# A change to a kernel

A Trainium2 kernel in Tile. Each change is traced through the code before it is run; then its result is given, and at the end why.

## The inputs

From the reference program:

~~~python
D_MODEL = 2048
BATCH = 1
SEQ = 512
DEPTH = 1
DEC_BATCH = 8
DEC_SEQ = 1
PAST_LEN = 4096
PAGE_SIZE = 128
MIX_DIM = D_MODEL
CONV_DIM = MIX_DIM // 2
CONV_GROUPS = 16
CONV_WIDTH = 3
GLA_HEADS = 4
GLA_V_DIM = MIX_DIM - CONV_DIM
GLA_QK_DIM = GLA_V_DIM // 2
GLA_DK = GLA_QK_DIM // GLA_HEADS
GLA_DV = GLA_V_DIM // GLA_HEADS
GATE_RANK = 16
GATE_TAU = 16.0
GLA_CHUNK = 64
D_FF = 5632
EPS = 1e-6
_S1 = CONV_DIM
_S2 = _S1 + CONV_DIM
_S3 = _S2 + CONV_DIM
_S4 = _S3 + GLA_QK_DIM
_S5 = _S4 + GLA_QK_DIM
_S6 = _S5 + GLA_V_DIM
_S7 = _S6 + GLA_V_DIM
IN_COLS = _S7 + GATE_RANK
kernel_name = "hybrid_shortconv_gla_convffn_step"
_drawn_inputs = setup_inputs
def setup_inputs(seed: int = 0) -> dict:
    key = jax.random.key(seed)
    ks = jax.random.split(key, 20)
    nrm = jax.random.normal
    f32 = jnp.float32
    return {
        "x_prompt": nrm(ks[0], (BATCH, SEQ, D_MODEL), f32),
        "x_sample": nrm(ks[1], (DEC_BATCH, DEC_SEQ, D_MODEL), f32),
        "state_conv": nrm(ks[2], (DEPTH, DEC_BATCH, CONV_WIDTH - 1, CONV_DIM), f32),
        "state_gla": 0.5 * nrm(ks[3], (DEPTH, DEC_BATCH, GLA_HEADS, GLA_DK, GLA_DV), f32),
        "state_ffn_conv": nrm(ks[4], (DEPTH, DEC_BATCH, CONV_WIDTH - 1, D_FF), f32),
        "norm_mix_g": 1.0 + 0.02 * nrm(ks[5], (DEPTH, D_MODEL), f32),
        "w_in": nrm(ks[6], (DEPTH, D_MODEL, IN_COLS), f32) * D_MODEL ** -0.5,
        "conv_w": nrm(ks[7], (DEPTH, CONV_WIDTH, CONV_DIM), f32) * CONV_WIDTH ** -0.5,
        "gate_w2": nrm(ks[8], (DEPTH, GATE_RANK, GLA_QK_DIM), f32) * GATE_RANK ** -0.5,
        "gate_b": 0.1 * nrm(ks[9], (DEPTH, GLA_QK_DIM), f32),
        "gla_norm_g": 1.0 + 0.02 * nrm(ks[10], (DEPTH, GLA_V_DIM), f32),
        "w_out": nrm(ks[11], (DEPTH, MIX_DIM, D_MODEL), f32) * MIX_DIM ** -0.5,
        "norm_ffn_g": 1.0 + 0.02 * nrm(ks[12], (DEPTH, D_MODEL), f32),
        "w_up": nrm(ks[13], (DEPTH, D_MODEL, 2 * D_FF), f32) * D_MODEL ** -0.5,
        "ffn_conv_w": nrm(ks[14], (DEPTH, CONV_WIDTH, D_FF), f32) * CONV_WIDTH ** -0.5,
        "ffn_conv_b": 0.02 * nrm(ks[15], (DEPTH, D_FF), f32),
        "w_down": nrm(ks[16], (DEPTH, D_FF, D_MODEL), f32) * D_FF ** -0.5,
        "final_norm_g": 1.0 + 0.02 * nrm(ks[17], (D_MODEL,), f32),
    }
def setup_inputs(seed=0):
    import zlib
    import numpy as np
    out = dict(_drawn_inputs(seed))
    spreads = {}
    factors = {'gla_norm_g': 8.0, 'norm_ffn_g': 2.92, 'ffn_conv_b': 6.702, 'final_norm_g': 2.827}
    for name, (base, spread) in spreads.items():
        noise = np.random.default_rng([zlib.crc32(name.encode()), seed]).standard_normal(out[name].shape)
        drawn = base * np.exp(spread * noise) if base else spread * noise
        out[name] = __import__('jax').numpy.asarray(drawn.astype(out[name].dtype))
    for name, factor in factors.items():
        out[name] = (out[name] * factor).astype(out[name].dtype)
    return out
~~~

## The kernel

This version passes the check below. Parts that the changes do not touch are left out, as marked.

~~~python
from collections import deque
from contextlib import ExitStack
import concourse.bass as bass
import concourse.tile as tile
from concourse import mybir
from concourse.masks import make_identity
from concourse._compat import with_exitstack
F32 = mybir.dt.float32
F32R = mybir.dt.float32r
U8 = mybir.dt.uint8
AF = mybir.ActivationFunctionType
ALU = mybir.AluOpType
PSUM = bass.MemoryType.PSUM
DRAM = bass.MemoryType.DRAM
P = 128
D = 2048
KD = D // P
NP = 512
NS = 8
T = NP + NS
HT = T // 2
NH = 4
DV = 256
# ... lines 24 to 38 left out
):
    nc = tc.nc
    x_prompt = x_prompt[0]
    x_sample = x_sample[:, 0, :]
    w_in, w_out, w_up, w_down = w_in[0], w_out[0], w_up[0], w_down[0]
    cp = ctx.enter_context(tc.tile_pool(name="consts", bufs=1))
    wp = ctx.enter_context(tc.tile_pool(name="weights", bufs=3))
    tp = ctx.enter_context(tc.tile_pool(name="tmp", bufs=8))
# ... lines 47 to 74 left out
    def tmp():
        return tp.tile([P, T], F32, tag="t", name="t")
    def two(ap):
        return ap.rearrange("p (a b) -> p a b", a=2)
    def load(w, k0, nk, c0, ncol):
        raw = wp.tile([P, 1024], F32, tag="raw", name="raw")[:, : nk * ncol]
# ... lines 81 to 90 left out
        nc.vector.tensor_tensor(lo, raw, hi.bitcast(F32), op=ALU.subtract)
# ... lines 92 to 97 left out
    def split(src, hi, lo, scale=None):
        if scale is None:
            nc.scalar.activation(hi, src, AF.Copy)
            nc.vector.tensor_tensor(lo, src, hi.bitcast(F32), op=ALU.subtract)
        else:
            nc.scalar.activation(hi, src, AF.Copy, scale=scale)
            nc.vector.scalar_tensor_tensor(
                lo, src, scale, hi.bitcast(F32), op0=ALU.mult, op1=ALU.subtract
            )
    def halves(t):
        return t[:, :HT], t[:, HT:T]
    def mm3(outs, lhs, acts, first, last):
        wh, wl = lhs
        xh, xl = acts
        for i, (w, x) in enumerate(((wh, xh), (wl, xh), (wh, xl))):
            for o, xx in zip(outs, x):
                nc.tensor.matmul(o, w, xx, start=first and i == 0, stop=last and i == 2)
    soon, queue, extra = deque(), deque(), deque()
    def tick():
        if soon:
            soon.popleft()()
            return
        while queue:
# ... lines 121 to 123 left out
            except StopIteration:
                queue.popleft()
# ... lines 126 to 130 left out
    def span(ps, w, acts, k0, pk0, nk, nkt):
        outs = [x[:, :HT] for x in ps]
        for k in range(k0, k0 + nk):
            mm3(outs, (w[0][:, k - pk0, :], w[1][:, k - pk0, :]), acts[k], k == 0, k == nkt - 1)
    def group(w, c0, acts, ws=None):
        ps = new_mm()
        ws = ws or [piece(w, k0, 8, c0, P) for k0 in (0, 8)]
        for k0 in range(0, KD, 4):
            span(ps, ws[k0 // 8], acts, k0, k0 // 8 * 8, 4, KD)
            tick()
        if extra:
            step = InOrder(nc.gpsimd.engine, nc.sync.engine).after_all()
            if next(extra[0], extra) is extra:
                extra.popleft()
            step()
        return ps
    idn = cp.tile([P, P], F32, name="idn")
    make_identity(nc, idn)
    ones = cp.tile([P, P], F32, name="ones")
    nc.vector.memset(ones, 1.0)
    eps_t = cp.tile([P, 1], F32, name="eps_t")
# ... lines 152 to 163 left out
    for k in range(KD):
        if k < KD // 2:
# ... lines 166 to 168 left out
            xa.append([(halves(x)[k % 2], halves(y)[k % 2]) for x, y in zip(b11, b12)])
        else:
            xw[0, k], xw[1, k] = pair_tiles(bigA, f"x{k}")
            xa.append([halves(xw[i, k]) for i in range(2)])
    xT_d = dp.tile([KD, P, T], F32, name="xT_d")
    x1_d = dp.tile([KD, P, T], F32, name="x1_d")
    o_d = dp.tile([NH * 2, P, T], F32, name="o_d")
    g_d = [dp.tile([7, 2, 4, P, HT], F32, name=f"g_d{c}") for c in range(2)]
    t_d = dp.tile([3, 3, P, T], F32, name="t_d")
    mt_d = dp.tile([4, 4, P, T], F32, name="mt_d")
    v_d = dp.tile([NH, NS, DV], F32, name="v_d")
    par = cp.tile([P, 68], F32, name="par")
    parf = cp.tile([P, 176], F32, name="parf")
# ... lines 182 to 188 stand in the diff
    fcw, fcb = parf[:, 0 : 3 * NF], parf[:, 3 * NF : 4 * NF]
    def ptt(out, a, b, op):
        nc.gpsimd.tensor_tensor(out, a, b, op=op)
    def newton(r, v, t, eng):
        eng.tensor_tensor(t, r, r, op=ALU.mult)
# ... lines 194 to 202 left out
    masks = {}
    idn8 = cp.tile([P, P], U8, name="idn8")
    def make_masks(mkp):
        nc.gpsimd.tensor_copy(idn8, idn)
        for s in LEVELS:
            mf = mkp.tile([P, P], F32, tag="mf", name="mf", bufs=2)
            nb = P // (2 * s)
            nc.gpsimd.memset(mf, 1.0)
            m3 = mf.rearrange("p (n h s) -> p n h s", n=nb, h=2)
            nc.gpsimd.memset(m3[:, :, 0, :], 0.0)
            nc.gpsimd.affine_select(
                out=m3[:, :, 1, :], in_=m3[:, :, 1, :], compare_op=ALU.is_ge, fill=0.0,
                base=0, pattern=[[-2 * s, nb], [0, s]], channel_multiplier=1,
            )
            nc.gpsimd.affine_select(
                out=m3[:, :, 1, :], in_=m3[:, :, 1, :], compare_op=ALU.is_ge, fill=0.0,
                base=s - 1, pattern=[[2 * s, nb], [0, s]], channel_multiplier=-1,
            )
            masks[s] = cp.tile([P, P], U8, name=f"mask{s}")
            nc.gpsimd.tensor_copy(masks[s], mf)
    with ExitStack() as es:
        sp = es.enter_context(tc.tile_pool(name="start", bufs=1))
        tpp = es.enter_context(tc.tile_pool(name="startps", bufs=2, space=PSUM))
        def tps():
            return tpp.tile([P, 1024], F32, tag="tp", name="tp")
        wg = sp.tile([P, KD, P], F32R, name="wg")
        nc.gpsimd.memset(wg.bitcast(F32), 0.0)
# ... lines 230 to 239 stand in the diff
                    for b in range(2):
                        nc.tensor.matmul(
                            ps[b][:, :HT], wg[:, k, :], xa[k][j][b],
                            start=k == 0 and j == 0, stop=k == KD - 1 and j == 1,
# ... lines 244 to 249 stand in the diff
            n = dst.shape[2]
            nc.sync.dma_start(dst, x_prompt[:, f0 : f0 + n].rearrange("(t p) f -> p t f", p=P))
        def x_part(k, t):
            c, j = k // 4, k % 4
            return xc[0][j][:, t, :] if c == 0 else xc[c][:, t, j * P : (j + 1) * P]
        cols = (3584, 3072)
        def load_w(c):
            raw = wp.tile([P, 1024], F32, tag="raw", name="raw")
            for c0, r in zip(cols, (raw[:, :512], raw[:, 512:])):
                nc.sync.dma_start(
                    r.rearrange("p (k c) -> p k c", k=4),
                    w_in[4 * c * P : 4 * (c + 1) * P, c0 : c0 + P].rearrange(
                        "(k p) c -> p k c", p=P
                    ),
                )
            return raw
# ... lines 266 to 271 stand in the diff
            load_x(xc[0][j], j * P)
        raws.append(load_w(1))
        load_x(xc[1], 512)
        r0 = 16
        for src, n in (
# ... lines 277 to 287 left out
        part = sp.tile([P, 4, 7], F32, name="part")
        var = sp.tile([P, 5], F32, name="var")
        nc.vector.memset(var, float(D))
        gm = sp.tile([P, 16], F32, name="gm")
        ps = tps()
        nc.tensor.transpose(ps[:, :16], prow[:16, :], idn[:16, :16])
        nc.vector.tensor_copy(gm, ps[:, :16])
        copies = {}
        def x_copy(k):
# ... lines 297 to 309 stand in the diff
            if k < 2:
                his, los = xa[k]
                for hi, x in zip(his, halves(ps)):
                    nc.vector.tensor_scalar(hi, x, gm[:, k : k + 1], None, op0=ALU.mult)
                for hi, lo, x in zip(his, los, halves(st)):
                    nc.vector.scalar_tensor_tensor(
                        lo, x, gm[:, k : k + 1], hi.bitcast(F32),
                        op0=ALU.mult, op1=ALU.subtract,
                    )
            elif k < KD // 2:
                for b, src in enumerate(halves(st)):
# ... lines 321 to 323 left out
        srow = sp.tile([P, P], F32, name="srow")
        frow = sp.tile([64, 11 * P], F32, name="frow")
        prow2 = sp.tile([P, P], F32, name="prow2")
        prow3 = sp.tile([P, P], F32, name="prow3")
# ... lines 328 to 344 left out
        def param_columns():
            ps = tps()
            nc.tensor.transpose(ps[:, :68], prow, idn[:68, :68])
            nc.tensor.transpose(ps[:, 128:256], srow, idn)
            nc.tensor.transpose(ps[:, 512:600], prow2[:88, :], idn[:88, :88])
            nc.tensor.transpose(ps[:, 600:688], prow3[:88, :], idn[:88, :88])
# ... lines 351 to 353 left out
        def state_columns():
            ps = tps()
            for j in range(11):
                nc.tensor.transpose(
                    ps[:, j * 64 : (j + 1) * 64], frow[:, j * P : (j + 1) * P], idn[:64, :64]
                )
            for g in range(4):
                nc.scalar.activation(
                    stf[:, g * 11 : (g + 1) * 11, :],
                    ps[:, : 11 * 64].rearrange("p (j g r) -> p j g r", j=11, g=4)[:, :, g, :],
                    AF.Copy,
                )
        def square(c, t):
            nc.scalar.activation(
                tmp()[:, :512], xc[c][:, t, :], AF.Square,
                accum_out=part[:, t, 3 + c : 4 + c],
            )
        def first_pass(w, x):
            for i, ps in enumerate(first):
                for o, xx in zip(ps, xa[0][x]):
                    nc.tensor.matmul(
                        o[:, :HT], ws[0][w][:, 4 * i, :], xx, start=w == x == 0, stop=False
# ... lines 376 to 388 left out
        for k in range(KD):
            c, t = k // 4, k % 4
            for i, ps in enumerate(first if k else ()):
                span(ps, ws[c], xa, k, 4 * (c - i), 1, KD)
            while upto < min(k + (3 if k < 3 else 4), KD):
                x_copy(upto)
                upto += 1
            if k + 2 < KD:
# ... lines 397 to 410 left out
            if k == 13:
                nc.scalar.activation(xs, xs, AF.Square, accum_out=var[:NS, 4:5])
# ... lines 413 to 423 left out
        rs, tn, vv = (sp.tile([P, 5], F32, name=f"rs{i}") for i in range(3))
# ... lines 425 to 428 left out
        glr_ps = [glr_tile[:, :512], glr_tile[:, 512:]]
        low_rank_gate(glr_ps, 0, 8)
        ps = tps()
        for t in range(4):
            nc.tensor.matmul(
                ps[:, t * P : (t + 1) * P], rs[:, t : t + 1].to_broadcast([P, P]), idn,
                start=True, stop=True,
            )
        nc.tensor.matmul(
            ps[:, NP:T], rs[:NS, 4:5].to_broadcast([NS, P]), idn[:NS, :NS],
            start=True, stop=True,
# ... lines 440 to 447 stand in the diff
    msp = rctx.enter_context(tc.tile_pool(name="misc", bufs=4, space=PSUM, side="right"))
    def bank():
        return msp.tile([P, 512], F32, tag="ms", name="ms")
    def evac(ps, out, r=R):
        for o, p, rr in zip(halves(out), ps, halves(r)):
            nc.vector.tensor_tensor(o, p[:, :HT], rr, op=ALU.mult)
# ... lines 454 to 459 left out
    def conv_rest(c, z, w, taps, j, st):
        tap = lambda i: w[:, i * taps + j : i * taps + j + 1]
        for i in (1, 0):
            nc.vector.scalar_tensor_tensor(
                c[:, :NP], z[:, i : i + NP], tap(i), c[:, :NP], op0=ALU.mult, op1=ALU.add
            )
            nc.vector.scalar_tensor_tensor(
                c[:, NP:T], st[:, i::2], tap(i), c[:, NP:T], op0=ALU.mult, op1=ALU.add
            )
    def conv(z, w, taps, j, st):
        c = tmp()
# ... lines 471 to 473 left out
    def rsqrt_sums(src):
        pss = []
        for b in range(2):
            pss.append(bank())
            nc.tensor.matmul(
                pss[b][:, :HT], ones, src[:, b * HT : (b + 1) * HT], start=True, stop=True
            )
        return pss
    def rsqrt_rest(pss, n, out):
        v, t = tmp()[:, :T], tmp()[:, :T]
        for ps, vv in zip(pss, halves(v)):
            nc.scalar.activation(vv, ps[:, :HT], AF.Identity, scale=1.0 / n, bias=eps_t)
# ... lines 486 to 488 left out
        newton(out, v, t, nc.vector if out is not R else nc.gpsimd)
# ... lines 490 to 503 left out
    def keep_last(z, j, n, new_p, new_s, get=None):
# ... lines 505 to 508 left out
        if get:
            nc.scalar.activation(last[0][:, :, jj], z[:, NP:], AF.Copy)
        else:
            nc.gpsimd.tensor_copy(last[0][:, :, jj], z[:, NP:])
        if jj == n - 1:
            lt, c0 = last[0], (j - n + 1) * P
            def out():
                ps = (get or bank)()
                nc.tensor.transpose(
                    ps[: 10 * n, :P], lt.rearrange("p r j -> p (r j)"), idn
                )
                flat = zp.tile([110, P], F32, tag="flat", name="flat", bufs=1)
                nc.scalar.activation(flat[: 10 * n, :], ps[: 10 * n, :P], AF.Copy)
# ... lines 522 to 529 left out
    def minus(out, ps, x):
        nc.vector.scalar_tensor_tensor(out, ps, -1.0, x, op0=ALU.mult, op1=ALU.subtract)
    def add(out, x, y):
        nc.vector.tensor_tensor(out, x, y, op=ALU.add)
    def sub(out, x, y):
        nc.vector.tensor_tensor(out, x, y, op=ALU.subtract)
# ... lines 536 to 540 left out
    def load_form(kind, c, j):
# ... lines 542 to 545 left out
        for x in range(2):
            tiles = []
# ... lines 548 to 590 left out
    def mixer_sums():
        def place(n):
            return yt1.tile([P, T + 3], F32, tag=f"y{n}", name="yx")[:, :T]
        for g in (1, 2, 3, 0):
# ... lines 595 to 598 left out
            for q, x in enumerate(xg):
                m = first_tile("mix", g, q // 2)
                for j, h in enumerate(halves(x)):
                    nc.scalar.activation(h, h, AF.Copy, scale=gmix[:, m + j : m + j + 1])
# ... lines 603 to 629 left out
    def second_half(source):
        raw = {}
        for k in (1, 2):
            w = raw[2, k] = wxr.tile([P, 1024], F32, tag="raw", name="raw")
            src = source(2, k)
            nc.sync.dma_start(w.rearrange("p (k c) -> p k c", k=src.shape[1]), src)
        return raw
    def pair_sums(he, h):
        t21, t34 = tmp()[:, :T], tmp()[:, :T]
        (b11, b12), (b21, b22), (t2, t1), (t3, t4) = map(halves, (he, h, t21, t34))
# ... lines 640 to 644 left out
    with ExitStack() as mix:
# ... lines 646 to 648 left out
        def mixed_done(k, y):
# ... lines 650 to 653 left out
            for src, f in ((halves(he)[0], 6), (t21, 0), (t34, 2), (y, 4)):
                n = 1 if f == 6 else 2
                stored(src, [dst[f : f + n, x, i] for x in range(2)], tmp())
# ... lines 657 to 659 left out
        def conv_tile(j):
            nonlocal in_order
            ps = group(w_in, 1024 + j * P, xa)
            cgr = tmp()
            evac(ps, cgr[:, :T])
            ps = group(w_in, 2048 + j * P, xa)
            hr = tmp()
# ... lines 667 to 675 left out
            bgr, ya = tmp(), tmp()[:, :T]
# ... lines 677 to 681 left out
        with ExitStack() as gl:
            gp = gl.enter_context(tc.tile_pool(name="gla", bufs=1))
            at = gp.tile([P, 4, P], F32, name="at")
            nc.gpsimd.memset(at, 0.0)
            qm = gp.tile([P, NS, 32], F32, name="qm")
            nc.gpsimd.memset(qm, 0.0)
            sel = gp.tile([P, NS], F32, name="sel")
            nc.gpsimd.memset(sel, 0.0)
            for j in range(4):
                nc.gpsimd.affine_select(
# ... lines 692 to 700 stand in the diff
                for c in range(c0, c0 + n):
                    nc.tensor.transpose(
                        pb[:, (c - c0) * P : (c - c0 + 1) * P], v[:, c * P : (c + 1) * P], idn
                    )
                nc.scalar.activation(
                    vt[:, c0 : c0 + n, d * P : (d + 1) * P],
                    pb[:, : n * P].rearrange("p (c k) -> p c k", c=n), AF.Copy,
                )
            def v_samples(v, h):
                ps = bank()
                for d in range(2):
                    nc.tensor.transpose(ps[:NS, d * P : (d + 1) * P], v[d][:, NP:T], idn)
                vss = gp.tile([NS, DV], F32, tag="vss", name="vss")
                nc.scalar.activation(vss, ps[:NS, :DV], AF.Copy)
                nc.sync.dma_start(v_d[h], vss)
            def gla_head(h, q, k, vt):
                bias = gb[:, h : h + 1]
                a, g = tmp(), tmp()
                for b in range(2):
# ... lines 720 to 726 stand in the diff
                    nc.vector.tensor_scalar(
                        g[:, u], ps[:, :HT], bias, 0.0, op0=ALU.add, op1=ALU.min
                    )
                nc.scalar.activation(a[:, :T], a[:, :T], AF.Exp, scale=-1.0)
                nc.scalar.activation(a[:, :T], a[:, :T], AF.Ln, bias=ones[:, 0:1])
                nc.vector.tensor_tensor(g[:, :T], g[:, :T], a[:, :T], op=ALU.subtract)
                bc = gp.tile([P, 4, P], F32, tag="bc", name="bc")
# ... lines 734 to 738 left out
                asm = gp.tile([P, NS], F32, tag="asm", name="asm", bufs=2)
                nc.scalar.activation(asm, g[:, NP:T], AF.Exp, scale=1.0 / TAU)
                nc.vector.tensor_copy(
                    qm.rearrange("p b c -> p (b c)")[:, 0 : 7 * 33 + 1 : 33], q[:, NP:T]
                )
                yield
                q4 = q[:, :NP].rearrange("p (c i) -> p c i", c=4)
                k4 = k[:, :NP].rearrange("p (c i) -> p c i", c=4)
                def level(s):
                    nb = NP // (2 * s)
                    lv = lambda x: x.rearrange("p (n h s) -> p n h s", n=nb, h=2)
                    bv = lv(bc.rearrange("p c i -> p (c i)"))
                    mid = bv[:, :, 0, s - 1 : s].to_broadcast([P, nb, s])
                    e = gp.tile([P, NP], F32, tag="e", name="e", bufs=2)
                    L = gp.tile([P, NP], F32, tag="L", name="L", bufs=2)
                    ev, Lv = lv(e), lv(L)
                    ptt(ev[:, :, 1, :], bv[:, :, 1, :], mid, ALU.subtract)
                    ptt(ev[:, :, 0, :], mid, bv[:, :, 0, :], ALU.subtract)
                    nc.scalar.activation(e, e, AF.Exp, scale=1.0 / TAU)
                    nc.vector.tensor_tensor(
                        Lv[:, :, 1, :], ev[:, :, 1, :], lv(q[:, :NP])[:, :, 1, :], op=ALU.mult
                    )
                    nc.vector.tensor_tensor(
                        Lv[:, :, 0, :], ev[:, :, 0, :], lv(k[:, :NP])[:, :, 0, :], op=ALU.mult
                    )
                    return L
# ... lines 765 to 774 stand in the diff
                    )
                def sample_load(b0):
                    s0 = gp.tile([P, 2, DV], F32, tag="s0", name="s0", bufs=3)
                    nc.sync.dma_start(
                        s0, state_gla[0, b0 : b0 + 2, h].rearrange("b k v -> k b v")
                    )
                    vb = gp.tile([P, 2, DV], F32, tag="vb", name="vb", bufs=2)
                    nc.sync.dma_start(vb, v_d[h, b0 : b0 + 2].partition_broadcast(P))
                    return s0, vb
                def sample_pair(b0, s0, vb):
                    for i in range(2):
                        b = b0 + i
                        nc.scalar.activation(
                            vb[:, i, :], vb[:, i, :], AF.Copy, scale=k[:, NP + b : NP + b + 1]
                        )
                        nc.vector.scalar_tensor_tensor(
                            s0[:, i, :], s0[:, i, :], asm[:, b : b + 1], vb[:, i, :],
                            op0=ALU.mult, op1=ALU.add,
                        )
                    nc.sync.dma_start(
# ... lines 795 to 820 stand in the diff
                        pb[:, :256].rearrange("p (c n s) -> p c n s", c=4, n=nb),
                    )
                scores(k4, q4, idn8)
                Ls = [level(LEVELS[0])]
                yield
                Ls.append(level(LEVELS[1]))
                loaded = sample_load(0)
# ... lines 828 to 843 stand in the diff
                        qb = gp.tile([P, 4, P], F32, tag="qb", name="qb")
                        nc.scalar.activation(qb, bc, AF.Exp, scale=1.0 / TAU)
                        ec = gp.tile([P, 4], F32, tag="ec", name="ec")
                        nc.gpsimd.tensor_copy(ec, qb[:, :, P - 1])
                        kc = gp.tile([P, 4, P], F32, tag="e", name="kc", bufs=2)
                        ptt(
                            kc, bc[:, :, P - 1 : P].to_broadcast([P, 4, P]), bc, ALU.subtract
# ... lines 851 to 854 left out
                    if i == 6:
                        os_ = gp.tile([P, DV], F32, tag="os", name="os")
                        nc.scalar.activation(os_, pos[:, :DV], AF.Copy)
                    yield
                o = gp.tile([P, 2, T], F32, tag="o", name="o")
                pb = bank()
                for c in range(4):
                    nc.tensor.transpose(pb[:, c * P : (c + 1) * P], kc[:, c, :], idn)
                kt = gp.tile([P, 4, P], F32, tag="L", name="kt", bufs=2)
                nc.scalar.activation(kt, pb.rearrange("p (c k) -> p c k", c=4), AF.Copy)
                pb = bank()
                for d in range(2):
                    nc.tensor.matmul(
                        pb[:, d * NS : (d + 1) * NS], os_[:, d * P : (d + 1) * P], sel,
                        start=True, stop=True,
                    )
                nc.scalar.activation(
                    o[:, :, NP:T], pb[:, : 2 * NS].rearrange("p (d b) -> p d b", d=2), AF.Copy
                )
                yield
                S = gp.tile([P, DV], F32, tag="S", name="S")
                for c in range(4):
                    po = bank()
                    for d in range(2):
                        out = po[:, d * P : (d + 1) * P]
                        nc.tensor.matmul(
                            out, vt[:, c, d * P : (d + 1) * P], at[:, c, :],
# ... lines 882 to 888 left out
                    nc.scalar.activation(
                        o[:, :, c * P : (c + 1) * P],
                        po[:, :DV].rearrange("p (d i) -> p d i", d=2), AF.Copy,
                    )
                    pS = bank()
                    nc.tensor.matmul(pS[:, :DV], kt[:, c, :], vt[:, c, :], start=True, stop=True)
                    if c == 0:
                        nc.vector.tensor_copy(S, pS[:, :DV])
                    else:
                        nc.vector.scalar_tensor_tensor(
                            S, S, ec[:, c : c + 1], pS[:, :DV], op0=ALU.mult, op1=ALU.add
# ... lines 900 to 903 left out
                sq, sq2, ro = tmp(), tmp(), tmp()
# ... lines 905 to 908 left out
                rsqrt_wide(sq[:, :T], DV, ro[:, :T])
# ... lines 910 to 918 left out
            for h in range(NH):
# ... lines 920 to 922 left out
                k = gp.tile([P, T], F32, tag="qk", name="k", bufs=5)
# ... lines 924 to 926 left out
                q = gp.tile([P, T], F32, tag="qk", name="q", bufs=5)
                for o, p, rr in zip(halves(q), ps, halves(R)):
                    nc.vector.scalar_tensor_tensor(
                        o, p[:, :HT], QSCALE, rr, op0=ALU.mult, op1=ALU.mult
                    )
                vt = gp.tile([P, 4, DV], F32, tag="vt", name="vt", bufs=2)
# ... lines 933 to 962 left out
        w, src = wp.tile([P, 1024], F32, tag="raw", name="raw"), source(1, k)
        return w, (w.rearrange("p (k c) -> p k c", k=src.shape[1]), src)
    def weights(source, dma7, early=None):
        s = wxp.tile([P, 1024], F32, tag="s", name="s", bufs=1)
        raw = {}
        if early:
            raw = early
# ... lines 970 to 972 left out
        raw[1, 2], rest = raw_tile(source, 2)
# ... lines 974 to 982 left out
        sums = {
            5: plus(s, raw[2, 2], raw[2, 1]), 6: plus(s, s, raw[1, 1]), 3: plus(s, s, raw[1, 2]),
        }
        if not dma7:
            sums[7] = plus(raw[2, 1], raw[2, 1], raw[1, 1])
        return dict(
            src=src, sums=sums, bank={}, used=set(), rest=rest,
            seventh=dma_plus(raw[2, 1], raw[1, 1]) if dma7 else lambda: None,
# ... lines 991 to 1000 left out
    def begin(n):
        kind, at = groups[n]
        state[kind, at] = weights(
            source(kind, at), kind == "up" or kind in ("mix", "wo") and at[0] > 0,
# ... lines 1005 to 1008 left out
    def prepare(i):
        def sum_next():
            if i + 1 < len(order):
                kind, at, r = order[i + 1]
                if r in state[kind, at]["sums"]:
                    state[kind, at]["sums"][r]()
# ... lines 1015 to 1017 left out
        kind, at, r = order[i]
        src = state[kind, at]["src"][r]
        his[i] = wp.tile([P, 1024], F32R, tag="hi", name="hi")
        nc.scalar.activation(his[i], src, AF.Copy)
        if not in_place:
            sum_next()
        los[i] = wp.tile([P, 1024], F32R, tag="lo", name="lo")
        nc.vector.tensor_tensor(los[i], src, his[i].bitcast(F32), op=ALU.subtract)
# ... lines 1026 to 1030 left out
    def up_product(i):
        kind, at, r = order[i]
        st = state[kind, at]
        b = BANK[r]
        if b not in st["bank"]:
            st["bank"][b] = mm_bank()[:, :HT]
        wh, wl = (x.rearrange("p (k c) -> p k c", k=8) for x in (his.pop(i), los.pop(i)))
        for k in range(8):
            xh, xl = xq[INPUT[r], k]
            for j, (w, x) in enumerate(((wh, xh), (wl, xh), (wh, xl))):
                nc.tensor.matmul(
                    st["bank"][b], w[:, k, :], x, start=b not in st["used"] and k == 0 and j == 0,
# ... lines 1043 to 1045 left out
    def copied(st, b):
        st["bank"][b] = bank()[:, :HT]
        st["used"].add(b)
        nc.scalar.activation(st["bank"][b], st["bank"]["a"], AF.Copy)
    def up_finish(i):
        kind, (t,), r = order[i]
        st = state[kind, (t,)]
        bk = st["bank"]
# ... lines 1054 to 1058 left out
        elif r == 5:
            st["c"] = tmp()[:, :HT]
            nc.scalar.activation(st["c"], bk["c"], AF.Copy)
        elif r == 7:
            st["v"] = tmp()
            add(st["v"][:, HT:T], bk["a"], st["c"])
        elif r == 4:
            nc.scalar.activation(st["v"][:, :HT], bk["a"], AF.Copy)
        z1, z2 = st["z"][:, 2 : 2 + HT], st["z"][:, 2 + HT : 2 + T]
        if r == 2 and t < 2:
            nc.scalar.activation(z1, bk["e"], AF.Copy)
        elif r == 2:
            nc.vector.tensor_tensor(z1, bk["e"], R[:, :HT], op=ALU.mult)
        elif r == 3:
# ... lines 1073 to 1079 stand in the diff
    def mix_finish(i):
        kind, (n,), r = order[i]
        st = state[kind, (n,)]
        bk = st["bank"]
        what, j = MIX[n]
# ... lines 1085 to 1088 left out
        elif r == 5:
            st["c"] = tmp()[:, :HT]
            nc.scalar.activation(st["c"], bk["c"], AF.Copy)
        elif r in (2, 7):
            st[r] = tmp()[:, :T]
        if r in (2, 3):
            u = halves(st[2])
            f = halves(conv_z[j] if what == "b" else R)
# ... lines 1097 to 1100 left out
            elif what == "ch":
                nc.scalar.activation(u[0], bk["e"], AF.Copy)
            else:
                mult(u[0], bk["e"], f[0])
        elif r in (7, 4):
            v = halves(st[7])
            if r == 7:
                add(v[1], bk["a"], st["c"])
            if what == "b":
                f = halves(conv_z[j + 1])
# ... lines 1111 to 1114 left out
            elif r == 4:
                nc.scalar.activation(v[0], bk["a"], AF.Copy)
    def mix_gate(n):
        st = state.pop(("mix", (n,)))
        u, v = st[2], st[7]
        what, j = MIX[n]
        if what == "ch":
# ... lines 1122 to 1124 left out
            mult(z, z, R2)
            yield 1.5
            c = tmp()
            tap = cw[:, 16 + j : 17 + j]
            nc.scalar.activation(c[:, :T], z, AF.Copy, scale=tap)
# ... lines 1130 to 1133 left out
            nc.vector.scalar_tensor_tensor(
                z, c[:, :T], 1.0 if j % 2 == 0 else -1.0, R, op0=ALU.mult, op1=ALU.mult
# ... lines 1136 to 1139 left out
        if what == "og":
            k = 8 + j
            mult(v, v, R)
            on = [tmp()[:, :T] for _ in range(2)]
# ... lines 1144 to 1153 left out
    def leave(k, u, v, late=False):
# ... lines 1155 to 1157 left out
        stored(halves(u)[0], [dst[6:7, x, i] for x in range(2)], fh())
# ... lines 1159 to 1165 left out
        st = state.pop(("up", (t,)))
# ... lines 1167 to 1170 left out
        nc.vector.tensor_tensor(x, x, R, op=ALU.mult)
# ... lines 1172 to 1200 left out
        stored(halves(he)[0], [dst[6, x, i] for x in range(2)], fh())
# ... lines 1202 to 1240 left out
        st = state[kind, (c, g)]
# ... lines 1242 to 1244 left out
        ps = inner(st["bank"][b])
# ... lines 1246 to 1258 left out
        st = state[kind, (c, g)]
# ... lines 1260 to 1284 left out
    ssq, loaded = [], deque()
# ... lines 1286 to 1380 left out
    on = [tmp()[:, :T] for _ in range(2)]
    for j, x in enumerate(on):
        nc.sync.dma_start(x, o_d[j])
    ps = new_mm()
    span(ps, ws_og[0], xa, 0, 0, 8, KD)
    ws = [parts(*raws[0])]
    span(ps, ws_og[1], xa, 8, 8, 8, KD)
# ... lines 1388 to 1391 left out
    y8, y9 = zpad[0][:, 2 : 2 + T], tmp()[:, :T]
# ... lines 1393 to 1395 left out
    ps = new_mm()
    span(ps, ws[0], xa, 0, 0, 8, KD)
# ... lines 1398 to 1400 left out
    span(ps, ws[1], xa, 8, 8, 8, KD)
# ... lines 1402 to 1405 left out
    mult(R2, R, R)
# ... lines 1407 to 1420 left out
    def put_sums():
        for x, n in zip(put[6:], (1, 1.5, 2, 3.5, 4, 4.5, 5)):
# ... lines 1423 to 1426 left out
    for i, (kind, at, r) in enumerate(order):
# ... lines 1428 to 1435 left out
        if i in (NM, NU):
            rctx.close()
            dnp[0] = rctx.enter_context(
                tc.tile_pool(name="downr", bufs=1, space=PSUM, side="right")
# ... lines 1440 to 1443 left out
        elif i == NW:
# ... lines 1445 to 1447 left out
            msp = rctx.enter_context(
                tc.tile_pool(name="misc", bufs=4, space=PSUM, side="right")
            )
        (up_product if kind in ("mix", "up") else chunk_product)(i)
        if j == 0:
            if n and groups[n - 1][0] in ("mix", "up"):
                before, (t,) = groups[n - 1]
                steps.append([(gate if before == "up" else mix_gate)(t), i, 0])
# ... lines 1456 to 1462 stand in the diff
        run_steps(i)
        if i in (NM, NU):
            marked(seeded["e"], xd[kind, 0, 1][0][0])
        if i in (NM + 2, NU + 2):
            marked(seeded["f"], xd[kind, 0, 1][0][0])
        if i in (0, NW):
            new = [bank() for _ in range(4)]
        if i in (0, 2, NW, NW + 2):
            x = xq[1, 0][0]
            for ps in new[:2] if i in (0, NW) else new[2:]:
                nc.tensor.matmul(ps[:, :HT], x[:, :P], x, start=True, stop=True)
# ... lines 1474 to 1481 left out
        if i == NW + 7:
            factors = rsqrt_rest(norm_sums(), D, R)
        if i in (NW + 8, NW + 9):
            next(factors)
        if kind == "wo":
            c, g = at
# ... lines 1488 to 1506 left out
        if kind == "down":
            c, g = at
# ... lines 1509 to 1541 left out
    def half(b, tiles):
        t0, n = PARTS[b]
        fin = fp.tile([P, len(tiles), D], F32, name=f"y{b}")
# ... lines 1545 to 1547 left out
        def rows(m):
            if m % 4 == 0:
                pt[0] = [bank() for _ in tiles]
# ... lines 1551 to 1649 left out
~~~

## The check

Each version is built for the chip and then run in the instruction-level simulator with its race detector on. The run must end, and the outputs must be finite and agree with the reference within bounds. A version can fail by a data race, a semaphore race, a deadlock, NaN or inf, wrong values, a read of memory that it has not written, or a refusal by the build. The simulator fills memory that was never written with NaN and refuses most reads of bytes that still belong to an earlier tile. Tile gives a tile its slot at its first write; tiles of one tag take their slots in the order in which the code first writes them, while other ready work may be reordered; a deadlock over slots is found when the kernel is built. The race detector takes semaphore waits and drains, with what follows from them, as order. Queue order serves between TensorE's matmuls and transposes, except in the row-tile case below; on another engine it does not order a compute instruction's write after an earlier compute instruction's read, whatever the distance. It also counts as data races, when nothing orders them, two engines on one PSUM bank and 32-partition quadrant, reads included; two matmuls from different row tiles of one tiling mode into one bank and quadrant; and two Pool instructions in which different Q7 cores both read or both write the same 16 partitions, the cores being counted from each operand's start partition. A wait on an engine's compute instruction covers its earlier compute instructions. Most reads of SBUF or PSUM bytes last written under another tensor's name are refused, padding included.

## Change 1, to the kernel above

~~~diff
--- before.py
+++ after.py
@@ -182,7 +182,7 @@
     stc = cp.tile([P, 8, 16], F32, name="stc")
     stf = cp.tile([P, NF, 16], F32, name="stf")
     R = cp.tile([P, T], F32, name="R")
-    glr = cp.tile([P, T], F32, tag="glr", name="glr")[:32, :]
+    glr = cp.tile([P, T + 3], F32R, tag="glr", name="glr")[:, 3:]
     gmix, gffn, gb, gng, cw = (
         par[:, 0:16], par[:, 16:32], par[:, 32:36], par[:, 36:44], par[:, 44:68]
     )
@@ -230,10 +230,15 @@
         def low_rank_weights():
             raw = sp.tile([P, KD, RANK], F32, name="wgraw")
             nc.sync.dma_start(raw, w_in[:, 6144:6160].rearrange("(k p) c -> p k c", p=P))
-            nc.scalar.activation(wg[:, :, 0:16], raw, AF.Copy)
+            for i in range(3):
+                nc.scalar.activation(wg[:, :, 32 * i : 32 * i + 16], raw, AF.Copy)
             nc.vector.tensor_tensor(
                 wg[:, :, 16:32], raw, wg[:, :, 0:16].bitcast(F32), op=ALU.subtract
             )
+            for i in (1, 2):
+                nc.gpsimd.tensor_copy(
+                    wg[:, :, 32 * i + 16 : 32 * i + 32], wg[:, :, 16:32].bitcast(F32)
+                )
         def low_rank_gate(ps, k0, nk):
             for k in range(k0, k0 + nk):
                 for j in range(2):
@@ -244,6 +249,8 @@
                         )
         prow = sp.tile([68, P], F32, name="prow")
         xs = sp.tile([NS, D], F32, name="xs")
+        xsr = sp.tile([P, P], F32, name="xsr")
+        xsT = sp.tile([P, KD, NS], F32, name="xsT")
         xc = [[sp.tile([P, 4, P], F32, name=f"x0{j}") for j in range(4)]]
         xc += [sp.tile([P, 4, 512], F32, name=f"xc{c}") for c in range(1, 4)]
         def load_x(dst, f0):
@@ -266,6 +273,8 @@
         nc.scalar.dma_start(prow[0:16, :], norm_mix_g[0].rearrange("(k p) -> k p", p=P))
         load_x(xc[0][0], 0)
         nc.scalar.dma_start(xs, x_sample)
+        for k in range(KD):
+            nc.gpsimd.dma_start(xsr[NS * k : NS * (k + 1), :], x_sample[:, k * P : (k + 1) * P])
         nc.scalar.preload_act_table_set("natural_log_exp_and_others")
         raws = [load_w(0)]
         for j in (1, 2, 3):
@@ -297,13 +306,20 @@
             ps = tps()
             for t in range(4):
                 nc.tensor.transpose(ps[:, t * P : (t + 1) * P], x_part(k, t), idn)
-            nc.tensor.transpose(ps[:, NP:T], xs[:, k * P : (k + 1) * P], idn[:NS, :NS])
+            n = T if k < 2 else NP
+            if k < 2:
+                nc.tensor.transpose(ps[:, NP:T], xs[:, k * P : (k + 1) * P], idn[:NS, :NS])
             st = tmp()[:, :T]
             copies[k] = st, ps
+            if k == 2:
+                nc.tensor.transpose(ps[:, NP : NP + P], xsr, idn)
+                nc.vector.tensor_copy(xsT.rearrange("p k b -> p (k b)"), ps[:, NP : NP + P])
+            if k >= 2:
+                nc.gpsimd.tensor_copy(st[:, NP:], xsT[:, k, :])
             if k < 4:
-                nc.scalar.activation(st, ps[:, :T], AF.Copy)
+                nc.scalar.activation(st[:, :n], ps[:, :n], AF.Copy)
             else:
-                nc.vector.tensor_copy(st, ps[:, :T])
+                nc.vector.tensor_copy(st[:, :n], ps[:, :n])
         def x_split(k):
             st, ps = copies.pop(k)
             nc.gpsimd.dma_start(xT_d[k], st)
@@ -440,8 +456,13 @@
         )
         nc.vector.tensor_copy(R, ps[:, :T])
         low_rank_gate(glr_ps, 8, 8)
-        for o, ps, r in zip(halves(glr), glr_ps, halves(R)):
-            nc.vector.tensor_tensor(o, ps[:32, :HT], r[:32, :], op=ALU.mult)
+        gate_rows = tmp()[:96, :T]
+        for o, ps, r in zip(halves(gate_rows), glr_ps, halves(R)):
+            nc.vector.tensor_tensor(o, ps[:96, :HT], r[:96, :], op=ALU.mult)
+        nc.scalar.activation(glr[:96, :], gate_rows, AF.Copy)
+        nc.vector.tensor_tensor(
+            glr[64:96, :], gate_rows[64:96, :], glr[64:96, :].bitcast(F32), op=ALU.subtract
+        )
         state_columns()
         make_masks(sp)
         in_order()
@@ -692,9 +713,14 @@
                     out=sel, in_=sel, compare_op=ALU.not_equal, fill=1.0,
                     base=-32 * j, pattern=[[-1, NS]], channel_multiplier=1,
                 )
-            w2s = gp.tile([32, 512], F32, name="w2s")
-            for i in range(2):
-                nc.sync.dma_start(w2s[16 * i : 16 * (i + 1), :], gate_w2[0])
+            w2raw = wp.tile([P, 1024], F32, tag="raw", name="raw")[:96, :512]
+            for i in range(6):
+                nc.sync.dma_start(w2raw[16 * i : 16 * (i + 1), :], gate_w2[0])
+            w2s = gp.tile([96, 512], F32R, name="w2s")
+            nc.scalar.activation(w2s, w2raw, AF.Copy)
+            nc.vector.tensor_tensor(
+                w2s[32:64, :], w2raw[32:64, :], w2s[32:64, :].bitcast(F32), op=ALU.subtract
+            )
             done = [0]
             def v_rows(v, vt, d, c0, n):
                 pb = bank()
@@ -720,7 +746,7 @@
                     ps = bank()
                     u = slice(b * HT, (b + 1) * HT)
                     nc.tensor.matmul(
-                        ps[:, :HT], w2s[:, h * P : (h + 1) * P], glr[:, u],
+                        ps[:, :HT], w2s[:, h * P : (h + 1) * P], glr[:96, u],
                         start=True, stop=True,
                     )
                     nc.scalar.activation(a[:, u], ps[:, :HT], AF.Abs, bias=bias)
@@ -765,10 +791,12 @@
                 def scores(lhs, rhs, mask):
                     pb = bank()
                     for c in range(4):
-                        nc.tensor.matmul(
-                            pb[:, c * P : (c + 1) * P], lhs[:, c, :], rhs[:, c, :],
-                            start=True, stop=True,
-                        )
+                        for t in (0, 64):
+                            nc.tensor.matmul(
+                                pb[t : t + 64, c * P + t : c * P + t + 64],
+                                lhs[:, c, t : t + 64], rhs[:, c, t : t + 64],
+                                start=True, stop=True, tile_position=(0, t),
+                            )
                     nc.vector.copy_predicated(
                         at, mask[:, None, :].to_broadcast([P, 4, P]),
                         pb.rearrange("p (c i) -> p c i", c=4),
@@ -795,26 +823,39 @@
                         new_gla_s[0, b0 : b0 + 2, h].rearrange("b k v -> k b v"), s0
                     )
                     return s0
-                def sample_out(b0, s0):
-                    for i in range(2):
-                        b = b0 + i
-                        j = b % 4
+                def sample_out(b0):
+                    for j in range(4):
                         nc.tensor.matmul(
-                            pos[32 * j : 32 * (j + 1), :DV], qm[:, b, :], s0[:, i, :],
-                            start=b < 4, stop=b >= 4, tile_position=(0, 32 * j),
+                            pos[32 * j : 32 * (j + 1), :DV], qm[:, b0 + j, :],
+                            s0[j // 2][:, j % 2, :],
+                            start=b0 == 0, stop=b0 == 4, tile_position=(0, 32 * j),
                         )
+                    s0.clear()
                 def level_scores(L, s):
                     nb = P // (2 * s)
                     second = lambda x: x.rearrange(
                         "p c (n h s) -> p c n h s", n=nb, h=2
                     )[:, :, :, 1, :]
                     pb = bank()
+                    if nb == 1:
+                        for c in range(4):
+                            nc.tensor.matmul(
+                                pb[:64, c * 64 : (c + 1) * 64], L[:, c, :64], L[:, c, 64:],
+                                start=True, stop=True,
+                            )
+                        nc.vector.tensor_copy(
+                            at[:64, :, 64:], pb[:64, :256].rearrange("p (c i) -> p c i", c=4)
+                        )
+                        return
                     rhs = second(L)
                     for c in range(4):
-                        nc.tensor.matmul(
-                            pb[:, c * 64 : (c + 1) * 64], L[:, c, :], rhs[:, c],
-                            start=True, stop=True,
-                        )
+                        for t in range(2):
+                            nc.tensor.matmul(
+                                pb[64 * t : 64 * (t + 1), c * 64 + 32 * t : c * 64 + 32 * (t + 1)],
+                                L[:, c, 64 * t : 64 * (t + 1)],
+                                rhs[:, c, t * nb // 2 : (t + 1) * nb // 2],
+                                start=True, stop=True, tile_position=(0, 64 * t),
+                            )
                     mask = masks[s].rearrange("p (n h s) -> p n h s", n=nb, h=2)[:, :, 1, :]
                     nc.vector.copy_predicated(
                         second(at), mask[:, None].to_broadcast([P, 4, nb, s]),
@@ -828,16 +869,16 @@
                 yield
                 yield
                 pos = bank()
-                s0 = deque()
+                s0 = []
                 for i, s in enumerate(LEVELS):
                     L = Ls[i].rearrange("p (c i) -> p c i", c=4)
                     level_scores(L, s)
                     if i + 2 < len(LEVELS):
                         Ls.append(level(LEVELS[i + 2]))
+                    if i in (2, 4):
+                        sample_out(2 * i - 4)
                     if i < 4:
                         s0.append(sample_pair(2 * i, *loaded))
-                    if 2 <= i < 6:
-                        sample_out(2 * i - 4, s0.popleft())
                     if i < 3:
                         loaded = sample_load(2 * i + 2)
                     if i == len(LEVELS) - 3:
@@ -1073,7 +1114,7 @@
             add(z2, bk["f"], st["c"])
             if t >= 2:
                 nc.vector.tensor_tensor(z2, z2, R[:, HT:], op=ALU.mult)
-    R2 = cp.tile([P, T], F32, tag="glr", name="R2")
+    R2 = cp.tile([P, T + 3], F32, tag="glr", name="R2")[:, 3:]
     conv_z = {}
     def mult(out, x, y):
         nc.vector.tensor_tensor(out, x, y, op=ALU.mult)
@@ -1456,7 +1497,7 @@
             if kind == "wo" and at[0] == 1:
                 homes.update(FFN_HOMES)
                 if not ssq:
-                    ssq += [cp.tile([P, T], F32, tag="glr", name="ssq"), R]
+                    ssq += [cp.tile([P, T + 3], F32, tag="glr", name="ssq")[:, 3:], R]
                 steps.append([projected(at[1]), i, 0])
                 if at[1] == NG - 1:
                     steps.append([split_sums(), i, 0])
~~~

### Trace

1. Hunks in order.
- `glr`: F32 `[P,T][:32]` becomes F32R `[P,T+3][:, 3:]`, tag "glr".
- `low_rank_weights`: `wg` columns 0:32 replicated to 32:64 and 64:96.
- New SBUF tiles `xsr` [128,128], `xsT` [128,16,8]; 16 Pool DMAs fill `xsr`.
- `x_copy`: sample columns for k≥2 come from `xsT`; PSUM copy narrowed to `n`.
- `gate_rows` (tag "t", 96 partitions) is split into `glr` hi/lo.
- `w2raw` (tag "raw") and `w2s` [96,512] F32R; gate matmul has K=96.
- `scores`: only the two diagonal 64×64 blocks per chunk are written.
- `sample_out`: four matmuls per call; `s0` is a list (tag "s0", bufs=3).
- `level_scores`: own path for nb==1; column-tiled matmuls otherwise.
- Level loop: `sample_out` at i=2,4, before `sample_pair`.
- `R2`, `ssq`: shape follows tag "glr".

2. `wg`. ScalarE writes hi at columns 0:16, 32:48, 64:80. VectorE writes lo at 16:32, Pool copies it to 48:64 and 80:96. Columns 96:128 hold the `memset` zero. All Pool operands start at partition 0, so each Q7 core stays on its own 16 partitions. The output of `low_rank_gate` has rows 0:96 equal to three copies of [hi·x; lo·x], all written, since M=128.

3. Gate arithmetic. Call the 32-row block G. `glr[:96]` = hi(G) three times, then rows 64:96 become `gate_rows - hi` = lo(G). `w2s` rows 0:32 and 64:96 are hi(W), rows 32:64 become lo(W). The product over K=96 is hiW·hiG + loW·hiG + hiW·loG, the same three terms as `mm3`. Both subtractions have their two SBUF inputs on one start partition (64 and 64; 32 and 32), which is legal. The six DMAs cover rows 0..95 of `w2raw`. The offset `[:, 3:]` is 12 bytes, a multiple of the element size. The matmul reads `glr[:96, u]`, columns 3..522 of the tile, all written by the activation.

4. `xsr`/`xsT`. Row 8k+b of `xsr` holds x_sample[b, 128k:128k+128]; k=15 ends at row 128. The transpose puts it at [p, 8k+b], which is `"p k b -> p (k b)"`. `x_copy` runs with `upto` rising, so k=2 writes `xsT` before its own read `xsT[:, 2, :]`. `ps[:, 512:640]` is bank 1 of the 2-bank tile, read by VectorE; ScalarE reads `ps[:, :512]`, bank 0. In `x_split`, PSUM is read only under `if k < 2`, where n = T and columns 512:520 are written. For k≥2 `st[:, :512]` and `st[:, 512:520]` together fill `st`.

5. `scores`. For c=0: t=0 writes partitions 0:64 × columns 0:64, t=64 writes 64:128 × 64:128. For c=3: 0:64 × 384:448 and 64:128 × 448:512. Half of the bank is left unwritten. `copy_predicated` takes `pb.rearrange("p (c i) -> p c i", c=4)`, all 128 × 512 elements. The mask `idn8` selects only the diagonal, which lies in written blocks, so the values would be right. But the access pattern names partitions 0:64 × columns 64:128, which no instruction wrote under this tile. `bank()` makes a fresh tile of tag "ms" in a 4-slot pool, and earlier tiles used those banks: in `gla_head` the gate matmul writes `ps[:, :HT]`, 128 partitions × columns 0:260, and `v_rows` writes 128 partitions as well. Most reads of bytes that still belong to an earlier tile are refused. This is a stale read at the first `scores(k4, q4, idn8)` that executes, provided the operand's footprint counts as read under a zero predicate.

6. `level_scores`. With nb==1 (s=64), `pb[:64, :256]` is fully written by four matmuls and copied to `at[:64, :, 64:]`: keys 0:64, queries 64:128, correct. For s=32, nb=2: t=0 writes 0:64 × c·64..c·64+32, t=1 writes 64:128 × c·64+32..c·64+64. The moving slice `rhs[:, c, t*nb//2:(t+1)*nb//2]` has nb/2·s = 32 columns, as the output. The reader `pb[:, :256]` again spans unwritten quarters, the same exposure as step 5. All matmuls use row position 0, so no row-tile conflict arises. `start=True` with nothing accumulating is harmless.

7. Slots of tag "s0", bufs=3. Name the tiles A, B, C, D, each first written by the DMA in `sample_load`. A is loaded before the loop.
- i=0: `sample_pair(0, A, ..)`, load B.
- i=1: `sample_pair(2, B, ..)`, load C.
- i=2: `sample_out(0)` reads A and B (`s0[j // 2]`, j=0..3), clears; `sample_pair(4, C, ..)`; load D.
- i=3: `sample_pair(6, D, ..)`.
- i=4: `sample_out(4)` reads C and D.
Does D wait for a slot held by a later instruction? D needs the slot of A or B. Their last readers are the `new_gla_s` store and the `sample_out(0)` matmuls, all written earlier than the load of D, and those matmuls need only `qm`, A, B and `pos`. No cycle. A of the next head needs a slot that B has already released. Tag "vb" (bufs=2) keeps its order of use.

8. `pos` accumulation. `sample_out(0)`: `start=True` on quadrants 0..3, batch j into partitions 32j..32j+32. The Trainium skill, "PSUM — Partial Sum Buffer", states that a first matmul clears the written-bits only in the bank × quadrants it writes, so the four groups do not disturb each other. `sample_out(4)` adds batch 4+j with `start=False`. Two live tiles do not share a bank, so the `level_scores` matmuls between the calls leave `pos` alone. The write to `qm` at flat index 33b is [b, b], so batch b lands in row 32(b%4)+b, unchanged from before. `os_` is read at i=6, after i=4.

9. Tag "raw" and "t". `w2raw` takes one of 3 slots and is released after the activation and the subtraction. How many "raw" tiles are held at that point lies in lines left out. `gate_rows` is one more "t" tile out of 8, released after the subtraction; the holders of other "t" tiles are partly left out too.

10. Tag "glr", bufs=1. `R2` gets the slot at `mult(R2, R, R)`; its place relative to the last gate matmul follows the same program order as before, and its readers use the same `[:, 3:]` view that is written. Space: `w2s` stays 2048 bytes per partition, `glr` grows by 12 bytes, `xsr` and `xsT` add 1024 bytes; the total cannot be formed.

11. Weighing. No slot cycle, race or wrong index shows in the printed lines. Build risks exist (F32R writes from Pool, the 12-byte offset, `tile_position=(0, 64)` with float32 operands), but no printed line or rule makes any of them illegal. The fault that follows on every schedule is step 5: `copy_predicated` reads the full bank while the matmuls write only the diagonal blocks, and step 6 repeats it. The check refuses most reads of bytes last written under another name, padding included. The one open point is whether masked-off elements count as read; if they do not, the version computes correct values. The forecast is a refused read of stale PSUM bytes in `scores`.

Verdict before the run: it reads memory that it has not written, or goes out of bounds (chance of passing: 30 in 100).

### Result

The version read memory that it had not written, or went out of bounds.

~~~text
RuntimeError: Attempt to read data for psum tensor ms_1271 (id: 37) accessed memory that's potentially conflicting with
  - ms_1166 (line 471, id: 33)
~~~

## Trying a fix

Step 5 found this fault, and step 6 its repeat. `ms_1271` is the `bank()` tile being read and `ms_1166` an earlier one on those bytes; the message does not say which of the two readers ran. Both `copy_predicated` calls must name only blocks that the matmuls wrote.

~~~diff
--- before.py
+++ after.py
@@ -798,8 +798,10 @@
                                 start=True, stop=True, tile_position=(0, t),
                             )
-                    nc.vector.copy_predicated(
-                        at, mask[:, None, :].to_broadcast([P, 4, P]),
-                        pb.rearrange("p (c i) -> p c i", c=4),
-                    )
+                    for t in (0, 64):
+                        u = slice(t, t + 64)
+                        nc.vector.copy_predicated(
+                            at[u, :, u], mask[u, None, u].to_broadcast([64, 4, 64]),
+                            pb.rearrange("p (c i) -> p c i", c=4)[u, :, u],
+                        )
                 def sample_load(b0):
                     s0 = gp.tile([P, 2, DV], F32, tag="s0", name="s0", bufs=3)
@@ -858,8 +860,12 @@
                             )
                     mask = masks[s].rearrange("p (n h s) -> p n h s", n=nb, h=2)[:, :, 1, :]
-                    nc.vector.copy_predicated(
-                        second(at), mask[:, None].to_broadcast([P, 4, nb, s]),
-                        pb[:, :256].rearrange("p (c n s) -> p c n s", c=4, n=nb),
-                    )
+                    for t in range(2):
+                        u = slice(64 * t, 64 * (t + 1))
+                        m = slice(t * nb // 2, (t + 1) * nb // 2)
+                        nc.vector.copy_predicated(
+                            second(at)[u, :, m, :],
+                            mask[u, None, m, :].to_broadcast([64, 4, nb // 2, s]),
+                            pb[:, :256].rearrange("p (c n s) -> p c n s", c=4, n=nb)[u, :, m, :],
+                        )
                 scores(k4, q4, idn8)
                 Ls = [level(LEVELS[0])]
~~~

Each predicated copy now reads exactly the 64-partition blocks that its matmuls write: 64 columns per chunk in `scores`, 32 in `level_scores`. The masks select nothing outside these blocks, so `at` keeps its zeros there and the values stay right. No tile or slot is added. The risks are a size-1 dimension at s=32, where nb // 2 is 1, and a second fault in the gate or sample path that the stopped run never reached. Chance of passing: 82 in 100.

The patched version passed the check.

The run confirms that the gate, sample and score lines hold together once both readers are narrowed, with the version not run on a chip. The patch removes the refused reads and keeps the whole change, at two `copy_predicated` where each of the two readers had one. Both forms copy the same mask-selected elements into `at`, so the patch likely only quiets the check. The try's sentence that `at` keeps its zeros outside the blocks is too broad: `at[:64, :, 64:]` is the target of the `nb == 1` copy, and what holds is that the predicated copies leave `at` unchanged there. No run tested either hunk alone. Naming s=32 took `LEVELS`, which stands in left-out lines, as known.

## Why change 1 failed

The deciding rule is the check's: most reads of bytes last written under another tensor's name are refused, and the run shows that elements which a `copy_predicated` mask leaves out still count as read. In the original kernel full-height matmuls covered both reads, `pb` in `scores` and `pb[:, :256]` in `level_scores`.

On a chip (not run), likely only the checker objects: the Trainium skill, "PSUM — Partial Sum Buffer", states that unwritten bytes keep old, readable data, and `idn8` and `masks[s]` select only elements inside the written blocks.

The trace in hindsight. Step 5 decided it. Step 8 has a slip: at i=6 `os_` is not read but written, and `pos` is what is read there; its ordering after i=4 holds. The result settles the doubt of steps 5 and 11: masked-off elements count as read. It also settles the build risks of step 11, since the refusal comes from a run, so the build had accepted those lines. The patched version mends the place of step 6 as well as that of step 5. Step 5's examples of the earlier writer were guesses; the message gives only the tile and the line of its allocation, not the call that made it. Step 4's "PSUM is read only under `if k < 2`", step 6's s=64 (`LEVELS` is not printed), step 9 and step 10's ordering of `R2` rested on left-out lines.

To carry over. When matmuls are narrowed to write only part of a pooled PSUM tile, compare the written region with the full access pattern of each reader; for the check, a `copy_predicated` mask does not shrink what is read.
